# A change to a kernel

A Trainium2 kernel in raw Bass. Each change is traced through the code before it is run; then its result is given, and at the end why.

## The inputs

From the reference program:

~~~python
D_MODEL = 1024
BATCH = 1
SEQ = 512
DEPTH = 1
HEAD_DIM = 64
N_HEADS_MOBA = 8
N_HEADS_DSA = 8
ROT_DIM = HEAD_DIM // 4
ROPE_THETA = 500000.0
MOBA_BLOCK = 256
MOBA_TOPK = 3
MOBA_Q_CHUNK = 16
IDX_HEADS = 8
IDX_DIM = 64
DSA_TOPK_MAX = 256
DSA_Q_CHUNK = 64
N_GROUPS = 4
EXPERTS_PER_GROUP = 8
N_EXPERTS = N_GROUPS * EXPERTS_PER_GROUP
EXPERT_TOPK = 2
D_EXPERT = 512
MOE_ROWS = 256
PLE_DIM = 256
RMS_EPS = 1e-6
A_W = N_HEADS_MOBA * HEAD_DIM
B_W = N_HEADS_DSA * HEAD_DIM
IQ_W = IDX_HEADS * IDX_DIM
IN_SPLITS = (A_W, A_W, A_W, B_W, B_W, B_W, IQ_W, IDX_DIM, IDX_HEADS, D_MODEL, D_MODEL)
IN_COLS = sum(IN_SPLITS)
kernel_name = "hybrid_moba_dsa_hiermoe_ple"
_drawn_inputs = setup_inputs
def setup_inputs(seed: int = 0) -> dict:
    key = jax.random.key(seed)
    ks = jax.random.split(key, 20)
    f32 = jnp.float32
    nrm = lambda k, shape, fan_in: jax.random.normal(k, shape, f32) * (fan_in ** -0.5)
    gain = lambda k: 1.0 + 0.05 * jax.random.normal(k, (DEPTH, D_MODEL), f32)
    return {
        "x": jax.random.normal(ks[0], (BATCH, SEQ, D_MODEL), f32),
        "p": jax.random.normal(ks[1], (DEPTH, BATCH, SEQ, PLE_DIM), f32),
        "g_attn": gain(ks[2]),
        "w_in": nrm(ks[3], (DEPTH, D_MODEL, IN_COLS), D_MODEL),
        "w_br_a": nrm(ks[4], (DEPTH, A_W, D_MODEL), A_W),
        "w_br_b": nrm(ks[5], (DEPTH, B_W, D_MODEL), B_W),
        "w_out": nrm(ks[6], (DEPTH, D_MODEL, D_MODEL), D_MODEL),
        "g_ffn": gain(ks[7]),
        "w_grp": nrm(ks[8], (DEPTH, D_MODEL, N_GROUPS), D_MODEL),
        "b_grp": 0.01 * jax.random.normal(ks[9], (DEPTH, N_GROUPS), f32),
        "w_rt": nrm(ks[10], (DEPTH, D_MODEL, N_EXPERTS), D_MODEL),
        "b_rt": 0.01 * jax.random.normal(ks[11], (DEPTH, N_EXPERTS), f32),
        "w_gate": nrm(ks[12], (DEPTH, N_EXPERTS, D_MODEL, D_EXPERT), D_MODEL),
        "w_up": nrm(ks[13], (DEPTH, N_EXPERTS, D_MODEL, D_EXPERT), D_MODEL),
        "w_down": nrm(ks[14], (DEPTH, N_EXPERTS, D_EXPERT, D_MODEL), D_EXPERT),
        "g_ple": gain(ks[15]),
        "w_ple_gate": nrm(ks[16], (DEPTH, D_MODEL, D_MODEL), D_MODEL),
        "w_ple_proj": nrm(ks[17], (DEPTH, PLE_DIM, D_MODEL), PLE_DIM),
        "g_final": 1.0 + 0.05 * jax.random.normal(ks[18], (D_MODEL,), f32),
    }
def setup_inputs(seed=0):
    import zlib
    import numpy as np
    out = dict(_drawn_inputs(seed))
    spreads = {}
    factors = {'b_grp': 11.523, 'b_rt': 4.321, 'g_ple': 6.316}
    for name, (base, spread) in spreads.items():
        noise = np.random.default_rng([zlib.crc32(name.encode()), seed]).standard_normal(out[name].shape)
        drawn = base * np.exp(spread * noise) if base else spread * noise
        out[name] = __import__('jax').numpy.asarray(drawn.astype(out[name].dtype))
    for name, factor in factors.items():
        out[name] = (out[name] * factor).astype(out[name].dtype)
    return out
~~~

## The kernel

This version passes the check below. Parts that the changes do not touch are left out, as marked.

~~~python
import numpy as np
import concourse.bass as bass
from concourse import mybir
ALU = mybir.AluOpType
ACT = mybir.ActivationFunctionType
AX = mybir.AxisListType
F32 = mybir.dt.float32
I32 = mybir.dt.int32
F32R = mybir.dt.float32r
P = 128
S = 512
D = 1024
NT = S // P
KD = D // P
HD = 64
NH = 8
AW = NH * HD
ROT = HD // 4
HALF = ROT // 2
THETA = 500000.0
DSA_TOPK = min(256, S // 4)
NG, EPG = 4, 8
NE = NG * EPG
FE = 512
PLE = 256
EPS = 1e-6
NEG = -1.0e30
MARK = -3.0e38
CH = NT
HALF_W = 2048
RAW = 4
SPLIT = 3
AHEAD = 2
FIRST = 64
NOVER = 4 * S // (P + 1)
OOB = 1 << 20
IN_OFF = dict(qa=0, ka=AW, va=2 * AW, qb=3 * AW, kb=4 * AW, vb=5 * AW, iq=6 * AW,
              ix=7 * AW, ga=7 * AW + HD + NH, gb=7 * AW + HD + NH + D)
CONST_COLS = {}
_at = 0
for _name, _n in (("ident", P), ("before", P), ("causal", 2 * P * (NT + 1) // 2), ("cos", NT * NH * HALF),
                  ("sin", NT * NH * HALF), ("ones", P), ("desc_group", NT * NG), ("desc_expert", NT * NE),
                  ("four_e", NT * NE), ("token", NT), ("code", 1), ("limit", 1), ("places", 16)):
    CONST_COLS[_name] = (_at, _at + _n)
    _at += _n
NCONST = _at
def constants():
    c = np.zeros((P, NCONST), np.float32)
    def put(name, value):
        a, b = CONST_COLS[name]
        c[:, a:b] = np.asarray(value, np.float32).reshape(P, b - a)
# ... lines 52 to 71 left out
def attention_steps(branch):
    units = [(h, t) for h in range(NH) for t in range(NT)]
    out = []
    for u in range(len(units) + 3):
        if 2 <= u < len(units):
            out.append(("scores", branch, u))
        if 2 <= u < len(units) + 2:
            out.append(("turn_p", branch, u - 2))
        if u >= 3:
            out.append(("pv", branch, u - 3))
    return out
# ... lines 83 to 114 left out
def back_steps():
    st = [("ple_proj", n, 0) for n in range(2)]
    st += [("norm", "ple", 0)] + [("turn", "h3", c) for c in range(KD)]
    st += [("ple_gate", n, i) for n in range(2) for i in range(2)]
    st += [("norm", "final", 0)]
    return st
FRONT, BACK = front_steps(), back_steps()
WEIGHTS = ("z", "gate_a", "gate_b", "branch_a", "branch_b", "out", "ple_gate", "ple_proj")
N_EXP = 6 * NE
HALVES = [s for s in FRONT if s[0] in WEIGHTS]
N_FRONT = len(HALVES)
TAIL = [s for s in BACK if s[0] in WEIGHTS]
HALF_OF = {s: n for n, s in enumerate(HALVES)}
HALF_OF.update({s: N_FRONT + N_EXP + n for n, s in enumerate(TAIL)})
N_ALL = N_FRONT + N_EXP + len(TAIL)
LAST_OF = {"z": 1, "gate_a": 1, "gate_b": 1, "branch_a": 0, "branch_b": 0, "out": 1, "ple_gate": 1, "ple_proj": 0}
def last_half(s):
    return s[2] == (0 if s[1] == "ix" else LAST_OF[s[0]])
def place_banks():
    where, uses = {}, [0] * 8
    turns = rels = outs = 0
# ... lines 136 to 170 left out
BANK = place_banks()
GATES = [(s[0], s[1], t) for s in FRONT + BACK if s[0] in ("gate_a", "gate_b", "ple_gate") and s[2] for t in range(NT)]
BRANCHES = [(s[0], s[1], t) for s in FRONT + BACK if s[0] in ("branch_a", "branch_b", "ple_proj") for t in range(NT)]
ROPES = ["iq", "ix", "qa", "ka", "qb", "kb"]
STAGE = {name: n % 2 for n, name in enumerate(ROPES)}
SPLIT_TURNS = ("h", "oa", "ob", "merged", "h2", "h3", "p")
ROW_TURNS = ("h", "merged", "h2", "h3")
def tile_and_half(a, i):
    return (i % NT, i // NT) if a == "merged" else (i // 2, i % 2)
def raw_turn(n):
    return n % RAW, n // RAW + 1
def layer_kernel(nc, x, p, g_attn, w_in, w_br_a, w_br_b, w_out, g_ffn, w_grp, b_grp, w_rt, b_rt,
                 w_gate, w_up, w_down, g_ple, w_ple_gate, w_ple_proj, g_final, const, out):
    K = 1024
    base = (nc.sbuf_base + 31) // 32 * 32
    size = {"cst": 4 * NCONST, "raw": RAW * 8 * K, "whi": SPLIT * 8 * K, "wlo": SPLIT * 8 * K, "gain": 4 * K,
            "stage": 16 * K, "hi": 16 * K, "lo": 16 * K, "qk": 16 * K, "v": 8 * K, "rope": 4 * K, "work": 4 * K + 512,
            "o": 16 * K, "small": 12 * K, "ik": 2 * K, "misc": 6 * K}
    start = {}
    for name, n in size.items():
        start[name] = base
        base += (n + 31) // 32 * 32
    assert base <= nc.sbuf_usable_end, base
    def sb(name, region, shape, dt=F32, skip=0):
        return nc.alloc_sbuf_tensor_at(name, shape, dt, offset=start[region] + skip)
    misc_at = [0]
    def tiny(name, shape, dt=F32):
        n = 4 * int(np.prod(shape[1:]))
        at = misc_at[0]
        misc_at[0] += (n + 31) // 32 * 32
        assert misc_at[0] <= size["misc"], name
        return nc.alloc_sbuf_tensor_at(name, shape, dt, offset=start["misc"] + at)
    def sem(name):
        return nc.alloc_semaphore(name)
    cst = sb("cst", "cst", [P, NCONST])
    raw = sb("raw", "raw", [P, RAW, HALF_W])
    w_hi = sb("w_hi", "whi", [P, SPLIT, HALF_W], F32R)
    w_lo = sb("w_lo", "wlo", [P, SPLIT, HALF_W], F32R)
    gain = sb("gain", "gain", [P, D])
    stage_tok = sb("rows_tok", "stage", [P, NT, D])[:]
    stage_z = sb("z_chunks", "stage", [P, 2, NT, AW])[:]
    act_hi = sb("act_hi", "hi", [P, KD, S], F32R)
    act_lo = sb("act_lo", "lo", [P, KD, S], F32R)
    qt = sb("qt", "qk", [P, NT, S])[:]
    kt_ = sb("kt", "qk", [P, NT, S], skip=8 * K)[:]
    v_sb = sb("v", "v", [P, NT, AW])[:]
    rope_t = sb("rope_t", "rope", [P, NT, NH, 2 * ROT])
    work = sb("work", "work", [P, 9 * P])
    o_sb = {"a": sb("o_a", "o", [P, NT, AW])[:], "b": sb("o_b", "o", [P, NT, AW], skip=8 * K)[:]}
    iqt = sb("iqt", "o", [P, NT, S], skip=8 * K)[:]
    ikt = sb("ikt", "ik", [P, S])
    small = sb("small", "small", [P, 6, S])
    ot_hi = {x_: sb(f"ot_{x_}_hi", "qk", [P, NT, S], F32R, skip=8 * K * n)[:] for n, x_ in enumerate("ab")}
    ot_lo = {x_: sb(f"ot_{x_}_lo", "v", [P, NT, S], F32R, skip=8 * K * n)[:] for n, x_ in enumerate("ab")}
    xres = sb("x_after", "o", [P, NT, D])[:]
    junk0 = sb("squares", "o", [P, NT, D])[:]
    rt = sb("rt", "work", [P, 8 * NT * NE])
    xg = sb("xg", "stage", [P, 2, D])[:]
    y_sb = sb("y", "stage", [P, 2, D], skip=8 * K)[:]
    xt_hi = sb("xt_hi", "hi", [P, 2, KD, P], F32R)[:]
    xt_lo = sb("xt_lo", "hi", [P, 2, KD, P], F32R, skip=8 * K)[:]
    ht_hi = sb("ht_hi", "lo", [P, FE // P, P], F32R)[:]
    ht_lo = sb("ht_lo", "lo", [P, FE // P, P], F32R, skip=2 * K)[:]
    y_in = sb("y_in", "qk", [P, 2, 2 * D])[:]
    proj_sb = sb("ple_projected", "v", [P, 2, NT, 512])[:]
    assert size["v"] + size["rope"] + size["work"] >= 16 * K
    pin = sb("p_rows", "v", [P, NT, PLE])[:]
    pt_hi = sb("pt_hi", "v", [P, 2, S], F32R, skip=4 * K)[:]
    pt_lo = sb("pt_lo", "v", [P, 2, S], F32R, skip=8 * K)[:]
    iws = tiny("iws", [P, NT, NH])
    m8 = tiny("m8", [P, NT, 8])
    stat = tiny("stat", [P, 24])
# ... lines 243 to 262 left out
    def score(t):
        return work[:, score_at[t]:score_at[t] + (t + 1) * P]
    def turn_dst(s):
        _, a, i = s
        if a == "ix":
            return ikt[:]
        if a in ("iq", "qa", "qb", "ka", "kb"):
            return {"iq": iqt, "qa": qt, "qb": qt, "ka": kt_, "kb": kt_}[a][:, i, :]
        if a in ROW_TURNS:
            t, h = tile_and_half(a, i)
            return [v[:, 4 * h:4 * h + 4, t * P:(t + 1) * P] for v in (act_hi, act_lo)]
        hi, lo = {"oa": (ot_hi["a"], ot_lo["a"]), "ob": (ot_hi["b"], ot_lo["b"]), "p": (pt_hi, pt_lo)}[a]
        return hi[:, i, :], lo[:, i, :]
    def c(name):
        a, b = CONST_COLS[name]
        return cst[:, a:b]
    def c4(name, k):
        return c(name).rearrange("p (t k) -> p t k", k=k)
    ident = c("ident")
    psum = nc.alloc_psum_tensor("psum", [P, 8, S], F32)
    bank = [psum[:, b, :] for b in range(8)]
    h2_d = nc.dram_tensor("h2_rows", [S, D], F32, kind="Internal").ap()
    pairs_d = nc.dram_tensor("pair_rows", [2 * S, D], F32, kind="Internal").ap()
    table_d = nc.dram_tensor("slot_table", [P * NE * CH, 4], I32, kind="Internal").ap()
    bank_filled = [sem(f"bank_filled_{b}") for b in range(8)]
    bank_drained = [sem(f"bank_drained_{b}") for b in range(8)]
    raw_loaded = [sem(f"raw_loaded_{b}") for b in range(RAW)]
    hi_done, lo_done = sem("hi_done"), sem("lo_done")
    half_started = sem("half_started")
    turn_hi = sem("turn_hi")
    ix_t = sem("ix_t")
    logits_t = sem("logits_t")
    wr_split, eps_set = sem("wr_split"), sem("eps_set")
    merged_done, ple_added = sem("merged_done"), sem("ple_added")
    ident_in, const_in, x_in = sem("ident_in"), sem("const_in"), [sem(f"x_in_{t}") for t in range(NT)]
    gain_in, small_in, p_in = sem("gain_in"), sem("small_in"), sem("p_in")
# ... lines 299 to 318 left out
    def claim(pe, step):
        b, n = BANK[step]
        if n > 1:
            pe.wait_ge(bank_drained[b], n - 1)
        return bank[b]
    def filled(eng, step):
        b, n = BANK[step]
        eng.wait_ge(bank_filled[b], n)
        return bank[b]
    def drained(eng, step):
        b, n = BANK[step]
        eng.wait_ge(bank_drained[b], n)
    def tile_of(s, t):
        return (s[0], s[1], "tile", t)
    def half_view(buf, n, k):
        w = HD + NH if n == HALF_OF[("z", "ix", 0)] else HALF_W // 4
        return buf[:, 0:k * w].rearrange("p (k n) -> p k n", k=k)
    def tiles_in(s):
        return KD if s[1] == "ix" else PLE // P if s[0] == "ple_proj" else 4
    def columns_of(n):
        if n == HALF_OF[("z", "ix", 0)]:
            return KD * (HD + NH)
        return HALF_W // 2 if n in (HALF_OF[("ple_proj", 0, 0)], HALF_OF[("ple_proj", 1, 0)]) else HALF_W
    def x_turns(n_rows):
        return psum[:, 0:2, :].rearrange("p b (k s) -> p (b k) s", k=4)[:, :, 0:n_rows]
    def h_turns(n_rows):
        return bank[4].rearrange("p (k s) -> p k s", k=FE // P)[:, :, 0:n_rows]
    def split_high(act, n, i=0):
        b, turns = raw_turn(n)
        act.wait_ge(raw_loaded[b], 16 * turns + 48 * i)
        if n >= SPLIT:
            act.wait_ge(half_started, n - 1 + 12 * i)
        w = columns_of(n)
        act.copy(w_hi[:, n % SPLIT, 0:w], raw[:, b, 0:w]).then_inc(hi_done, 1)
    def split_low(dve, n, i=0):
        dve.wait_ge(hi_done, n + 1 + 12 * i)
        w = columns_of(n)
        dve.tensor_tensor(w_lo[:, n % SPLIT, 0:w], raw[:, n % RAW, 0:w], w_hi[:, n % SPLIT, 0:w].bitcast(F32),
                          ALU.subtract).then_inc(lo_done, 1)
    EXPERT_HALVES = ("up0", "up1", "gate0", "gate1", "down0", "down1")
    LAST_HALVES = ("up0", "up1", "down0", "down1")
    OVER_HALVES = ("gate0", "gate1", "up0", "up1", "down0", "down1")
    BASE_E = N_FRONT + 2
    def wait_for(eng, sem_, value):
        if not isinstance(value, int) or value > 0:
            eng.wait_ge(sem_, value)
    def unit(u):
        return u // NT, u % NT
    BR = {"a": 0, "b": 1}
    NU = NH * NT
    block = nc.Block()
    block.__enter__()
    @block.sync
    def _(sp):
        w_in_v = w_in[0].rearrange("(k p) n -> p k n", p=P)
        x_v = x[0].rearrange("(t p) d -> p t d", p=P)
        by_rows = lambda w: w.rearrange("(k p) n -> p k n", p=P)
        def load(n, src, i=0):
            if n >= RAW:
                sp.wait_ge(lo_done, n - RAW + 1 + 12 * i)
                if not isinstance(i, int):
                    sp.sem_inc(sp_steps, 1)
            w = columns_of(n)
            k = src.shape[1]
            sp.dma_start(raw[:, n % RAW, 0:w].rearrange("p (k n) -> p k n", k=k), src).then_inc(raw_loaded[n % RAW], 16)
        def source(s):
            kind, a, i = s
            if kind == "z":
                if a == "ix":
                    return w_in_v[:, :, IN_OFF[a]:IN_OFF[a] + HD + NH]
                return w_in_v[:, 4 * i:4 * i + 4, IN_OFF[a]:IN_OFF[a] + 512]
            if kind in ("gate_a", "gate_b"):
                off = IN_OFF["g" + kind[-1]] + 512 * a
                return w_in_v[:, 4 * i:4 * i + 4, off:off + 512]
            w = {"branch_a": w_br_a, "branch_b": w_br_b, "out": w_out, "ple_gate": w_ple_gate, "ple_proj": w_ple_proj}[kind]
            k = tiles_in(s)
            return by_rows(w[0])[:, k * i:k * (i + 1), a * 512:(a + 1) * 512]
# ... lines 396 to 407 left out
        def expert_source(name, e):
            what, h = name[:-1], int(name[-1])
            v = views[what][e]
            return v[:, :, h * 512:(h + 1) * 512] if what == "down" else v[:, 4 * h:4 * h + 4, :]
        def load_expert(e0, i=0):
            e = e0 + 2 * i
            names = EXPERT_HALVES if e0 != NE - 1 else LAST_HALVES
            for r, name in enumerate(names):
                load(BASE_E + 6 * e0 + r, expert_source(name, e + 1 if name.startswith("gate") else e), i)
# ... lines 417 to 425 left out
        with sp.If(n_over > 0):
            with sp.Fori(0, NOVER) as i:
                with sp.If(i < n_over):
                    sp.wait_ge(lo_done, N_FRONT + N_EXP)
                    code = sp.value_load(over[0:1, bass.ds(i, 1)], min_val=0, max_val=NE * CH - 1)
                    e = sp.snap(code // CH, min_val=0, max_val=NE - 1)
                    for r, name in enumerate(OVER_HALVES):
                        if r >= RAW:
                            sp.wait_ge(ov["lo"], 6 * i + (r - RAW + 1))
                            sp.sem_inc(sp_steps, 1)
                        if r:
# ... lines 437 to 458 left out
    def _(pe):
        def transposes(step, views):
            ps = claim(pe, step)
            for n, v in enumerate(views):
                mm = pe.transpose(ps[0:v.shape[1], n * P:(n + 1) * P], v, ident)
            mm.then_inc(bank_filled[BANK[step][0]], 1)
        def product(ps, pairs):
            for n, (a, b) in enumerate(pairs):
                mm = pe.matmul(ps, a, b, start=(n == 0), stop=(n == len(pairs) - 1))
            return mm
        def three(ps, left, right, first, last):
            ops = [(left[0], right[0]), (left[1], right[0]), (left[0], right[1])]
            mms = [pe.matmul(ps, a, b, start=first and n == 0, stop=last and n == 2) for n, (a, b) in enumerate(ops)]
            return mms[0], mms[2]
        def half_product(s, left, k0):
            n, k_n, last = HALF_OF[s], tiles_in(s), last_half(s)
            pe.wait_ge(lo_done, n + 1)
            hi, lo = half_view(w_hi[:, n % SPLIT], n, k_n), half_view(w_lo[:, n % SPLIT], n, k_n)
            w = hi.shape[2]
            for t in range(NT):
                b = BANK[tile_of(s, t)][0]
                if s[2] == 0:
                    claim(pe, tile_of(s, t))
                for k in range(k_n):
                    l_ = [v[:, k0 + k, t * P:(t + 1) * P] for v in left]
                    m0, m1 = three(bank[b][:, 0:w], l_, (hi[:, k, :], lo[:, k, :]), s[2] == 0 and k == 0,
                                   last and k == k_n - 1)
                    if t == 0 and k == 0:
                        m0.then_inc(half_started, 1)
                if last:
                    m1.then_inc(bank_filled[b], 1)
        def front_step(s):
# ... lines 491 to 493 left out
            if kind == "turn":
# ... lines 495 to 514 left out
                elif a == "p":
                    views = [pin[:, t, i * P:(i + 1) * P] for t in range(NT)]
                else:
                    views = [stage_z[:, STAGE[a], t, i * P:(i + 1) * P] for t in range(NT)]
                transposes(s, views)
            elif kind == "z":
                if s == ("z", "iq", 0):
                    for k in range(KD):
                        drained(pe, ("turn", "h", k))
                if a != "ix":
                    half_product(s, (act_hi, act_lo), 4 * i)
                    return
                n, w = HALF_OF[s], HD + NH
                pe.wait_ge(lo_done, n + 1)
                parts = [half_view(v[:, n % SPLIT], n, KD) for v in (w_hi, w_lo)]
                for k in range(KD):
                    m0, m1 = three(bank[7][0:w, :], [v[:, k, :] for v in parts], (act_hi[:, k, :], act_lo[:, k, :]),
                                   k == 0, k == KD - 1)
                    if k == 0:
                        m0.then_inc(half_started, 1)
                m1.then_inc(ix_t, 1)
            elif kind == "ix_back":
                pe.wait_ge(ix_t, 2)
                ps, w = claim(pe, s), HD + NH
# ... lines 539 to 590 left out
            elif kind == "router":
# ... lines 592 to 595 left out
                for k in range(KD):
                    _, mm = three(bank[1][0:w, :], (wr_hi[:, k, :], wr_lo[:, k, :]), (act_hi[:, k, :], act_lo[:, k, :]),
                                  k == 0, k == KD - 1)
                mm.then_inc(logits_t, 1)
                pe.wait_ge(logits_t, 2)
                ps = claim(pe, s)
                for t in range(NT):
# ... lines 603 to 625 left out
        pe.wait_ge(member_f, 1)
        pe.matmul(bank[3][:, 0:1], c("before"), over_f[:, 0:1], start=True, stop=True).then_inc(list_done, 1)
        pe.wait_ge(member_f, 2)
        pe.matmul(bank[4][0:1, 0:16], c("code"), over_f[:, 8:24], start=True, stop=True)
        pe.matmul(bank[5][0:1, 0:1], c("ones")[:, 0:1], over_f[:, 0:1], start=True, stop=True).then_inc(list_done, 1)
        def turn_rows(b, done, n_rows=FIRST):
            pe.sem_inc(pe_steps, 1)
            for k in range(KD):
                mm = pe.transpose(x_turns(n_rows)[:, k, :], xg[0:n_rows, b, k:D:KD], ident[0:n_rows, 0:n_rows])
            mm.then_inc(done, 1)
        def turn_hidden(done, n_rows=FIRST):
            pe.sem_inc(pe_steps, 1)
            for k in range(FE // P):
                mm = pe.transpose(h_turns(n_rows)[:, k, :], small[0:n_rows, 1, k * P:(k + 1) * P],
                                  ident[0:n_rows, 0:n_rows])
            mm.then_inc(done, 1)
        def expert_half(name, b, slot, started, n_rows=FIRST):
            what, h = name[:-1], int(name[-1])
            hi, lo = (v[:, slot].rearrange("p (k n) -> p k n", k=4) for v in (w_hi, w_lo))
            for k in range(4):
                if what == "down":
                    ps = bank[5 + h]
                    left = [v[:, k, 0:n_rows] for v in (ht_hi, ht_lo)]
                    first, last = k == 0, k == 3
                else:
                    ps = bank[2 if what == "gate" else 3]
                    left = [v[:, b, 4 * h + k, 0:n_rows] for v in (xt_hi, xt_lo)]
                    first, last = h == 0 and k == 0, h == 1 and k == 3
                m0, m1 = three(ps[0:n_rows, :], left, (hi[:, k, :], lo[:, k, :]), first, last)
                if k == 0:
                    m0.then_inc(started, 1)
            return m1
        def half_at(name, n, b, i=0):
            pe.wait_ge(lo_done, n + 1 + 12 * i)
            return expert_half(name, b, n % SPLIT, half_started)
        pe.wait_ge(over_list, 1)
        pe.wait_ge(gathered, 16)
        turn_rows(0, x_turned)
        pe.wait_ge(xt_done, 1)
        half_at("gate0", N_FRONT, 0)
        half_at("gate1", N_FRONT + 1, 0).then_inc(gate_done, 1)
        def expert(e0, i=0):
            e, b, n = e0 + 2 * i, e0 % 2, BASE_E + 6 * e0
            more = e0 != NE - 1
            wait_for(pe, hid_done, e)
            half_at("up0", n, b, i)
            if more:
                pe.wait_ge(gathered, 16 * e + 32)
                pe.wait_ge(xt_done, e + 1)
                turn_rows(1 - b, x_turned)
            half_at("up1", n + 1, b, i).then_inc(up_done, 1)
            if more:
                pe.wait_ge(xt_done, e + 2)
                pe.wait_ge(silu_done, e + 1)
                half_at("gate0", n + 2, 1 - b, i)
            pe.wait_ge(hid_done, e + 1)
            wait_for(pe, ht_done, e)
            turn_hidden(hid_turned)
            if more:
                half_at("gate1", n + 3, 1 - b, i).then_inc(gate_done, 1)
                n += 2
            pe.wait_ge(ht_done, e + 1)
            wait_for(pe, y_done, e)
            half_at("down0", n + 2, b, i)
            half_at("down1", n + 3, b, i).then_inc(down_done, 1)
# ... lines 691 to 696 left out
        with pe.If(n_over > 0):
            with pe.Fori(0, NOVER) as i:
                with pe.If(i < n_over):
# ... lines 700 to 703 left out
                    for r, name in enumerate(OVER_HALVES):
                        if name == "down0":
                            pe.wait_ge(ov["hid"], i + 1)
                            turn_hidden(ov["hid_turned"], P)
                            pe.wait_ge(ov["ht"], i + 1)
                        pe.wait_ge(ov["lo"], 6 * i + r + 1)
                        mm = expert_half(name, 0, r % SPLIT, ov["started"], P)
                        if r % 2:
# ... lines 712 to 718 left out
    def _(act):
# ... lines 720 to 737 left out
        def square_root(n, t):
            act.wait_ge(sumsq, NT * n + t + 1)
            act.activation(stat[:, 4 + t:5 + t], stat[:, t:t + 1], ACT.Sqrt, scale=1.0 / D, bias=eps[:, 0:1]
                           ).then_inc(root, 1)
        def step(s):
# ... lines 743 to 754 left out
            if kind == "turn":
                ps = filled(act, s)
                b = BANK[s][0]
                if a in SPLIT_TURNS:
                    if a in ROW_TURNS:
                        ps = ps.rearrange("p (k s) -> p k s", k=4)
                    act.copy(turn_dst(s)[0], ps).then_inc(turn_hi, 1)
                else:
                    act.copy(turn_dst(s), ps).then_inc(bank_drained[b], 1)
            elif kind == "z":
                if not last_half(s):
                    return
                if a == "ix":
                    act.wait_ge(ix_t, 1)
                    act.copy(small[0:HD + NH, 5, :], bank[7][0:HD + NH, :]).then_inc(ix_t, 1)
                    return
                if a in ROPES and ROPES.index(a) >= 2:
# ... lines 772 to 774 left out
                for t in range(NT):
                    tile = tile_of(s, t)
                    ps, b = filled(act, tile), BANK[tile][0]
                    if a in ("va", "vb"):
                        act.copy(v_sb[:, t, :], ps[:]).then_inc(bank_drained[b], 1)
                    else:
                        act.copy(stage_z[:, STAGE[a], t, :], ps[:]).then_inc(bank_drained[b], 1)
            elif kind == "ix_back":
                v = filled(act, s)[:, 0:NT * (HD + NH)].rearrange("p (t k) -> p t k", t=NT)
# ... lines 784 to 787 left out
            elif kind == "router":
                act.wait_ge(logits_t, 1)
                act.copy(small[0:NG + NE, 5, :], bank[1][0:NG + NE, :]).then_inc(logits_t, 1)
            elif kind in ("gate_a", "gate_b", "ple_gate"):
                if not last_half(s):
# ... lines 793 to 803 left out
            elif kind == "ple_proj" and a == 1:
                for n in range(2):
                    for t in range(NT):
                        ps, b = filled(act, (kind, n, "tile", t)), BANK[(kind, n, "tile", t)][0]
                        filled(act, (kind, 1, "tile", NT - 1))
                        act.copy(proj_sb[:, n, t, :], ps).then_inc(bank_drained[b], 1)
            elif kind == "rel":
                n = (a - 1) * NH + i
# ... lines 812 to 826 left out
            elif kind == "turn_p":
# ... lines 828 to 832 left out
                if i >= 2:
                    filled(act, ("pv", a, i - 2))
                act.copy(small[:, 4 + i % 2, 0:(t + 1) * P], ps[:, 0:(t + 1) * P]).then_inc(bank_drained[b], 1)
        act.wait_ge(eps_set, 1)
        for t in range(NT):
# ... lines 838 to 841 left out
        for s in FRONT:
# ... lines 843 to 845 left out
            if s == ("scores", "a", 0):
                filled(act, ("rel", NT - 1, NH - 1))
                act.dma_start(wr[:, :, 0:NG], w_grp[0].rearrange("(k p) n -> p k n", p=P)).then_inc(small_in, 16)
                act.dma_start(wr[:, :, NG:NG + NE], w_rt[0].rearrange("(k p) n -> p k n", p=P)).then_inc(small_in, 16)
            if s == ("turn", "oa", 0):
                act.wait_ge(small_in, 64)
                act.copy(wr_hi[:], wr[:]).then_inc(wr_split, 1)
            if s == ("out", 0, 0):
                for t in range(NT):
                    filled(act, ("branch_b", 1, "tile", t))
                act.dma_start(pin, p[0, 0].rearrange("(t p) d -> p t d", p=P)).then_inc(p_in, 16)
            if s == ("gate_a", 0, 0):
                for x_ in "ab":
                    for cc in range(NT):
                        filled(act, ("turn", "o" + x_, cc))
                act.dma_start(xres, x[0].rearrange("(t p) d -> p t d", p=P)).then_inc(x_back, 16)
            step(s)
            if s in (("turn", "h", 3), ("turn", "h", KD - 1)):
                split_high(act, 0 if s[2] == 3 else 1)
        act.wait_ge(normed, 2 * NT)
        act.dma_start(h2_d.rearrange("(t p) d -> p t d", p=P), stage_tok).then_inc(h2_out, 16)
# ... lines 867 to 872 left out
            ins = act.activation(rs_small[:, 4 * NT + NG * t:4 * NT + NG * (t + 1)], logits[:, t, 0:NG], ACT.Exp,
                                 bias=rs_small[:, t:t + 1], accum_out=rs_small[:, NT + t:NT + t + 1])
        ins.then_inc(gexp_done, 1)
        act.wait_ge(e2_done, 1)
        act.activation(rs_small[:, 3 * NT:4 * NT], rs_small[:, 2 * NT:3 * NT], ACT.Exp).then_inc(gexp_done, 1)
        act.wait_ge(table_written, 16 * 2 * NT)
        act.dma_start(table[:, 0:NE * CH, :].rearrange("p n w -> p (n w)"), table_d.rearrange("(p n) w -> p (n w)", p=P)
                      ).then_inc(table_in, 16)
        def rows_high(b, done, n_rows=FIRST):
            act.copy(xt_hi[:, b, :, 0:n_rows], x_turns(n_rows)).then_inc(done, 1)
        def silu(done, n_rows=FIRST):
            act.activation(small[0:n_rows, 0, :], bank[2][0:n_rows, :], ACT.Silu).then_inc(done, 1)
        def hidden_high(done, n_rows=FIRST):
            act.copy(ht_hi[:, :, 0:n_rows], h_turns(n_rows)).then_inc(done, 1)
        def weigh(b, done, n_rows=FIRST):
            act.activation(y_sb[0:n_rows, b], psum[0:n_rows, 5:7, :].rearrange("p b s -> p (b s)"), ACT.Copy,
                           scale=pair_of[0:n_rows, b, 2:3].bitcast(F32)).then_inc(done, 1)
        act.wait_ge(x_turned, 1)
        rows_high(0, xt_hi_done)
        split_high(act, N_FRONT + 2)
        split_high(act, N_FRONT + 3)
        act.wait_ge(gate_done, 1)
        silu(silu_done)
        def expert(e0, i=0):
            e, b, n = e0 + 2 * i, e0 % 2, BASE_E + 6 * e0
            more = e0 != NE - 1
            split_high(act, n + 2, i)
            if more:
                act.wait_ge(x_turned, e + 2)
                wait_for(act, up_done, e)
                rows_high(1 - b, xt_hi_done)
            split_high(act, n + 3, i)
            if more:
                split_high(act, n + 4, i)
            act.wait_ge(hid_turned, e + 1)
            wait_for(act, down_done, e)
            hidden_high(ht_hi_done)
            if more:
                split_high(act, n + 5, i)
                if e0 + 2 < NE:
                    split_high(act, n + 6, i)
                act.wait_ge(gate_done, e + 2)
                act.wait_ge(hid_done, e + 1)
                silu(silu_done)
                split_high(act, n + 7, i)
            act.wait_ge(down_done, e + 1)
            wait_for(act, scattered, 16 * e)
            act.wait_ge(pairs_set, e + 1)
            weigh(b, y_done)
# ... lines 922 to 928 left out
        with act.If(n_over > 0):
            with act.Fori(0, NOVER) as i:
                with act.If(i < n_over):
                    act.wait_ge(ov["turned"], i + 1)
                    rows_high(0, ov["xt_hi"], P)
                    for r, name in enumerate(OVER_HALVES):
# ... lines 935 to 940 left out
                        else:
                            act.wait_ge(half_started, N_FRONT + N_EXP)
                            act.wait_ge(down_done, NE)
                        act.copy(w_hi[:, r % SPLIT, :], raw[:, r % RAW, :]).then_inc(ov["hi"], 1)
                    act.wait_ge(ov["hid_turned"], i + 1)
                    hidden_high(ov["ht_hi"], P)
# ... lines 947 to 959 left out
    def _(dve):
        chain = [0]
        def link(ins):
            chain[0] += 1
            ins.then_inc(dve_chain, 1)
            dve.wait_ge(dve_chain, chain[0])
        def norm(n, src, t):
            dve.wait_ge(root, NT * n + t + 1)
            ms, sq, v, y, a, inv = (stat[:, 4 * k + t:4 * k + t + 1] for k in range(6))
# ... lines 969 to 978 left out
        def step(s):
# ... lines 980 to 1002 left out
            if kind == "turn":
# ... lines 1004 to 1010 left out
                ps = bank[b].rearrange("p (k s) -> p k s", k=4) if a in ROW_TURNS else bank[b]
                dve.tensor_tensor(lo, ps, hi.bitcast(F32), ALU.subtract).then_inc(bank_drained[b], 1)
            elif kind == "rel":
                t, h = a, i
# ... lines 1015 to 1087 left out
        def topk_round(r):
            if r == 0:
                dve.wait_ge(acc_done, (NT - 1) * NH)
            for t in range(1, NT):
                if r:
                    dve.wait_ge(mark_done, (NT - 1) * (r - 1) + t)
                dve.max(m8[:, t, :], score(t)).then_inc(max_done, 1)
            for t in range(1, NT):
                dve.wait_ge(max_done, (NT - 1) * r + t)
                dve.match_replace(score(t), m8[:, t, :], score(t), MARK).then_inc(mark_done, 1)
        def select():
            for t in range(1, NT):
                dve.wait_ge(mark_done, (NT - 1) * (DSA_TOPK // 8 - 1) + t)
                dve.tensor_scalar(score(t), score(t), 0.9 * MARK, NEG, ALU.is_gt, ALU.mult).then_inc(selected, 1)
            dve.wait_ge(selected, NT - 1)
        def route():
            def small_col(n):
                return rs_small[:, n * NT:(n + 1) * NT]
            def spread(v, k):
                return v.unsqueeze(2).to_broadcast([P, NT, k])
            def first_largest(dst, src, top, desc, k, tmp):
                link(dve.tensor_reduce(top, src, AX.X, ALU.max))
                link(dve.tensor_tensor(tmp, src, spread(top, k), ALU.is_equal))
                link(dve.tensor_tensor(tmp, tmp, desc, ALU.mult))
                link(dve.tensor_reduce(small_col(9), tmp, AX.X, ALU.max))
                link(dve.tensor_tensor(dst, tmp, spread(small_col(9), k), ALU.is_equal))
            def block_(n, k=NE):
                return rt[:, n * NT * NE:n * NT * NE + NT * k].rearrange("p (t k) -> p t k", t=NT)
# ... lines 1116 to 1177 left out
            dve.tensor_copy(over[0:1, 16:17], bank[5][0:1, 0:1]).then_inc(over_list, 1)
        dve.memset(eps[:], EPS).then_inc(eps_set, 1)
        dve.memset(table[:], OOB).then_inc(fill_ready, 1)
        dve.memset(rows[:], 0).then_inc(fill_ready, 1)
        norm(0, stage_tok, 0)
        for s in FRONT:
            if s == ("turn", "oa", 0):
                dve.wait_ge(wr_split, 1)
                dve.tensor_tensor(wr_lo[:], wr[:], wr_hi[:].bitcast(F32), ALU.subtract).then_inc(wr_split, 1)
            step(s)
            if s in (("turn", "h", 3), ("turn", "h", KD - 1)):
                split_low(dve, 0 if s[2] == 3 else 1)
        route()
        def rows_low(b, done, n_rows=FIRST):
            dve.tensor_tensor(xt_lo[:, b, :, 0:n_rows], x_turns(n_rows), xt_hi[:, b, :, 0:n_rows].bitcast(F32),
                              ALU.subtract).then_inc(done, 1)
        def hidden(done, n_rows=FIRST):
            dve.tensor_tensor(small[0:n_rows, 1, :], small[0:n_rows, 0, :], bank[3][0:n_rows, :], ALU.mult
                              ).then_inc(done, 1)
        def hidden_low(done, n_rows=FIRST):
            dve.tensor_tensor(ht_lo[:, :, 0:n_rows], h_turns(n_rows), ht_hi[:, :, 0:n_rows].bitcast(F32), ALU.subtract
                              ).then_inc(done, 1)
        dve.wait_ge(xt_hi_done, 1)
        rows_low(0, xt_done)
        split_low(dve, N_FRONT + 2)
        split_low(dve, N_FRONT + 3)
        def expert(e0, i=0):
            e, b, n = e0 + 2 * i, e0 % 2, BASE_E + 6 * e0
            more = e0 != NE - 1
            split_low(dve, n + 2, i)
            if more:
                dve.wait_ge(xt_hi_done, e + 2)
                rows_low(1 - b, xt_done)
            split_low(dve, n + 3, i)
            dve.wait_ge(silu_done, e + 1)
            dve.wait_ge(up_done, e + 1)
            wait_for(dve, hid_turned, e)
            hidden(hid_done)
            if more:
                split_low(dve, n + 4, i)
            dve.wait_ge(ht_hi_done, e + 1)
            hidden_low(ht_done)
            if more:
                split_low(dve, n + 5, i)
                split_low(dve, n + 6, i)
                split_low(dve, n + 7, i)
# ... lines 1224 to 1230 left out
        with dve.If(n_over > 0):
            with dve.Fori(0, NOVER) as i:
                with dve.If(i < n_over):
                    dve.wait_ge(ov["xt_hi"], i + 1)
                    rows_low(0, ov["xt"], P)
                    for r, name in enumerate(OVER_HALVES):
                        dve.wait_ge(ov["hi"], 6 * i + r + 1)
                        dve.tensor_tensor(w_lo[:, r % SPLIT, :], raw[:, r % RAW, :], w_hi[:, r % SPLIT, :].bitcast(F32),
                                          ALU.subtract).then_inc(ov["lo"], 1)
                    dve.wait_ge(ov["silu"], i + 1)
                    dve.wait_ge(ov["up"], i + 1)
                    hidden(ov["hid"], P)
                    dve.wait_ge(ov["ht_hi"], i + 1)
                    hidden_low(ov["ht"], P)
        for n in range(AHEAD):
# ... lines 1246 to 1249 left out
    def _(pool):
        chain = [0]
        def link(ins):
            chain[0] += 1
            ins.then_inc(pool_chain, 1)
            pool.wait_ge(pool_chain, chain[0])
# ... lines 1256 to 1278 left out
        for n in range(2 * NT):
            pool.indirect_dma_start(out=table_d, out_offset=bass.IndirectOffsetOnAxis(ap=dest[:, n:n + 1], axis=0),
                                    in_=rows[:, n, :], in_offset=None, bounds_check=P * NE * CH - 1,
                                    oob_is_err=False).then_inc(table_written, 16)
        def gather(b, done, n_rows=FIRST):
            pool.sem_inc(pool_steps, 1)
            pool.indirect_dma_start(out=xg[0:n_rows, b], out_offset=None, in_=h2_d,
                                    in_offset=bass.IndirectOffsetOnAxis(ap=row_of[0:n_rows, b, 0:1], axis=0),
                                    bounds_check=S - 1, oob_is_err=False).then_inc(done, 16)
        def scatter(b, done, n_rows=FIRST):
            pool.sem_inc(pool_steps, 1)
            pool.indirect_dma_start(out=pairs_d,
                                    out_offset=bass.IndirectOffsetOnAxis(ap=pair_of[0:n_rows, b, 1:2], axis=0),
                                    in_=y_sb[0:n_rows, b], in_offset=None,
                                    bounds_check=2 * S - 1, oob_is_err=False).then_inc(done, 16)
        pool.wait_ge(table_in, 16)
        for e in range(2):
            pool.tensor_copy(row_of[:, e, :], table[:, CH * e, :]).then_inc(rows_set, 1)
        for e in range(2):
# ... lines 1298 to 1300 left out
            gather(e, gathered)
        def expert(e0, i=0):
            e, b = e0 + 2 * i, e0 % 2
            if e0 != NE - 1:
                pool.wait_ge(gathered, 16 * e + 32)
                pool.tensor_copy(row_of[:, b, :].unsqueeze(1), table[:, bass.ds(CH * (e + 2), 1), :]
                                 ).then_inc(rows_set, 1)
                pool.wait_ge(rows_set, e + 3)
                pool.wait_ge(x_turned, e + 1)
                gather(b, gathered)
            wait_for(pool, scattered, 16 * e)
            pool.tensor_copy(pair_of[:, b, :].unsqueeze(1), table[:, bass.ds(CH * e, 1), :]).then_inc(pairs_set, 1)
            pool.wait_ge(pairs_set, e + 1)
            pool.wait_ge(y_done, e + 1)
            scatter(b, scattered)
# ... lines 1316 to 1338 left out
_INS = ["x", "p", "g_attn", "w_in", "w_br_a", "w_br_b", "w_out", "g_ffn", "w_grp", "b_grp", "w_rt", "b_rt",
        "w_gate", "w_up", "w_down", "g_ple", "w_ple_gate", "w_ple_proj", "g_final"]
def kernel(**inputs):
# ... lines 1342 to 1345 left out
    for name in _INS:
        a = np.ascontiguousarray(inputs[name])
        arrays[f"in_{name}"] = a
        args.append(nc.dram_tensor(f"in_{name}", a.shape, mybir.dt.from_np(a.dtype), kind="ExternalInput").ap())
    arrays["constants"] = constants()
    args.append(nc.dram_tensor("constants", (P, NCONST), F32, kind="ExternalInput").ap())
    out = nc.dram_tensor("out", (1, S, D), F32, kind="ExternalOutput").ap()
# ... lines 1353 to 1356 left out
~~~

## The check

Each version is built for the chip and then run in the instruction-level simulator with its race detector on. The run must end, and the outputs must be finite and agree with the reference within bounds. A version can fail by a data race, a semaphore race, a deadlock, NaN or inf, wrong values, a read of memory that it has not written, or a refusal by the build. The simulator fills memory that was never written with NaN and refuses most reads of bytes that still belong to an earlier tile. The race detector takes semaphore waits and drains, with what follows from them, as order. Queue order serves between TensorE's matmuls and transposes, except in the row-tile case below; on another engine it does not order a compute instruction's write after an earlier compute instruction's read, whatever the distance. It also counts as data races, when nothing orders them, two engines on one PSUM bank and 32-partition quadrant, reads included; two matmuls from different row tiles of one tiling mode into one bank and quadrant; and two Pool instructions in which different Q7 cores both read or both write the same 16 partitions, the cores being counted from each operand's start partition. A wait on an engine's compute instruction covers its earlier compute instructions. Most reads of SBUF or PSUM bytes last written under another tensor's name are refused, padding included.

## Change 1, to the kernel above

~~~diff
--- before.py
+++ after.py
@@ -28,8 +28,8 @@
 MARK = -3.0e38
 CH = NT
 HALF_W = 2048
-RAW = 4
-SPLIT = 3
+RAW, RAW_E = 4, 6
+SPLIT, SPLIT_E = 3, 4
 AHEAD = 2
 FIRST = 64
 NOVER = 4 * S // (P + 1)
@@ -178,7 +178,35 @@
 def tile_and_half(a, i):
     return (i % NT, i // NT) if a == "merged" else (i // 2, i % 2)
 def raw_turn(n):
-    return n % RAW, n // RAW + 1
+    if n < N_FRONT:
+        return n % RAW, 0, n // RAW + 1
+    m = n - N_FRONT
+    if m < N_EXP:
+        k = m % RAW_E
+        return ((N_FRONT + k) % RAW if k < RAW else k), 1, m // RAW_E + 1
+    return raw_turn(N_FRONT + (m - N_EXP) % RAW)[0], 2, (m - N_EXP) // RAW + 1
+def raw_before(n):
+    if n < N_FRONT + RAW:
+        return n - RAW
+    m = n - N_FRONT
+    if m < N_EXP:
+        return n - RAW_E
+    return N_FRONT + N_EXP - RAW_E + m - N_EXP if m < N_EXP + RAW else n - RAW
+def split_slot(n):
+    if n < N_FRONT:
+        return n % SPLIT
+    m = n - N_FRONT
+    if m < N_EXP:
+        return (N_FRONT + m % SPLIT_E) % SPLIT if m % SPLIT_E < SPLIT else SPLIT
+    return split_slot(N_FRONT + (m - N_EXP) % SPLIT)
+def split_before(n):
+    if n < N_FRONT + SPLIT:
+        return n - SPLIT
+    m = n - N_FRONT
+    if m < N_EXP:
+        return n - SPLIT_E
+    return N_FRONT + N_EXP - SPLIT_E + m - N_EXP if m < N_EXP + SPLIT else n - SPLIT
+assert N_EXP % RAW_E == 0 and N_EXP % SPLIT_E == 0 and 12 % RAW_E == 0 and 12 % SPLIT_E == 0
 def layer_kernel(nc, x, p, g_attn, w_in, w_br_a, w_br_b, w_out, g_ffn, w_grp, b_grp, w_rt, b_rt,
                  w_gate, w_up, w_down, g_ple, w_ple_gate, w_ple_proj, g_final, const, out):
     K = 1024
@@ -206,6 +234,12 @@
     raw = sb("raw", "raw", [P, RAW, HALF_W])
     w_hi = sb("w_hi", "whi", [P, SPLIT, HALF_W], F32R)
     w_lo = sb("w_lo", "wlo", [P, SPLIT, HALF_W], F32R)
+    raw_more = [sb(f"raw_more_{r}", r, [P, HALF_W]) for r in ("hi", "lo")]
+    w_hi_more = sb("w_hi_more", "qk", [P, HALF_W], F32R)
+    w_lo_more = sb("w_lo_more", "qk", [P, HALF_W], F32R, skip=8 * K)
+    raw_at = [raw[:, k, :] for k in range(RAW)] + [v[:] for v in raw_more]
+    w_hi_at = [w_hi[:, k, :] for k in range(SPLIT)] + [w_hi_more[:]]
+    w_lo_at = [w_lo[:, k, :] for k in range(SPLIT)] + [w_lo_more[:]]
     gain = sb("gain", "gain", [P, D])
     stage_tok = sb("rows_tok", "stage", [P, NT, D])[:]
     stage_z = sb("z_chunks", "stage", [P, 2, NT, AW])[:]
@@ -227,10 +261,11 @@
     rt = sb("rt", "work", [P, 8 * NT * NE])
     xg = sb("xg", "stage", [P, 2, D])[:]
     y_sb = sb("y", "stage", [P, 2, D], skip=8 * K)[:]
-    xt_hi = sb("xt_hi", "hi", [P, 2, KD, P], F32R)[:]
-    xt_lo = sb("xt_lo", "hi", [P, 2, KD, P], F32R, skip=8 * K)[:]
-    ht_hi = sb("ht_hi", "lo", [P, FE // P, P], F32R)[:]
-    ht_lo = sb("ht_lo", "lo", [P, FE // P, P], F32R, skip=2 * K)[:]
+    xt_hi = sb("xt_hi", "hi", [P, KD * P], F32R, skip=8 * K)[:]
+    xt_lo = sb("xt_lo", "hi", [P, KD * P], F32R, skip=12 * K)[:]
+    assert 2 * FIRST == P
+    ht_hi = sb("ht_hi", "lo", [P, FE // P, P], F32R, skip=8 * K)[:]
+    ht_lo = sb("ht_lo", "lo", [P, FE // P, P], F32R, skip=10 * K)[:]
     y_in = sb("y_in", "qk", [P, 2, 2 * D])[:]
     proj_sb = sb("ple_projected", "v", [P, 2, NT, 512])[:]
     assert size["v"] + size["rope"] + size["work"] >= 16 * K
@@ -286,7 +321,8 @@
     table_d = nc.dram_tensor("slot_table", [P * NE * CH, 4], I32, kind="Internal").ap()
     bank_filled = [sem(f"bank_filled_{b}") for b in range(8)]
     bank_drained = [sem(f"bank_drained_{b}") for b in range(8)]
-    raw_loaded = [sem(f"raw_loaded_{b}") for b in range(RAW)]
+    raw_loaded = [[sem(f"{phase}_loaded_{b}") for b in range(n)]
+                  for phase, n in (("front", RAW), ("expert", RAW_E), ("tail", RAW))]
     hi_done, lo_done = sem("hi_done"), sem("lo_done")
     half_started = sem("half_started")
     turn_hi = sem("turn_hi")
@@ -344,17 +380,22 @@
     def h_turns(n_rows):
         return bank[4].rearrange("p (k s) -> p k s", k=FE // P)[:, :, 0:n_rows]
     def split_high(act, n, i=0):
-        b, turns = raw_turn(n)
-        act.wait_ge(raw_loaded[b], 16 * turns + 48 * i)
-        if n >= SPLIT:
-            act.wait_ge(half_started, n - 1 + 12 * i)
+        b, group, turns = raw_turn(n)
+        act.wait_ge(raw_loaded[group][b], 16 * turns + 16 * (12 // RAW_E) * i)
+        if split_before(n) >= (0 if n < N_FRONT + SPLIT else N_FRONT):
+            act.wait_ge(half_started, split_before(n) + 2 + 12 * i)
+        elif n >= N_FRONT:
+            for t in range(NT):
+                filled(act, ("branch_b", 1, "tile", t))
         w = columns_of(n)
-        act.copy(w_hi[:, n % SPLIT, 0:w], raw[:, b, 0:w]).then_inc(hi_done, 1)
+        act.copy(w_hi_at[split_slot(n)][:, 0:w], raw_at[b][:, 0:w]).then_inc(hi_done, 1)
     def split_low(dve, n, i=0):
         dve.wait_ge(hi_done, n + 1 + 12 * i)
-        w = columns_of(n)
-        dve.tensor_tensor(w_lo[:, n % SPLIT, 0:w], raw[:, n % RAW, 0:w], w_hi[:, n % SPLIT, 0:w].bitcast(F32),
+        w, k = columns_of(n), split_slot(n)
+        dve.tensor_tensor(w_lo_at[k][:, 0:w], raw_at[raw_turn(n)[0]][:, 0:w], w_hi_at[k][:, 0:w].bitcast(F32),
                           ALU.subtract).then_inc(lo_done, 1)
+    def xt_view(v, b, n_rows):
+        return v[:, b * KD * n_rows:(b + 1) * KD * n_rows].rearrange("p (k s) -> p k s", k=KD)
     EXPERT_HALVES = ("up0", "up1", "gate0", "gate1", "down0", "down1")
     LAST_HALVES = ("up0", "up1", "down0", "down1")
     OVER_HALVES = ("gate0", "gate1", "up0", "up1", "down0", "down1")
@@ -374,13 +415,17 @@
         x_v = x[0].rearrange("(t p) d -> p t d", p=P)
         by_rows = lambda w: w.rearrange("(k p) n -> p k n", p=P)
         def load(n, src, i=0):
-            if n >= RAW:
-                sp.wait_ge(lo_done, n - RAW + 1 + 12 * i)
+            before = raw_before(n)
+            if before >= (0 if n < N_FRONT + RAW else N_FRONT):
+                sp.wait_ge(lo_done, before + 1 + 12 * i)
                 if not isinstance(i, int):
                     sp.sem_inc(sp_steps, 1)
+            elif n >= N_FRONT:
+                sp.wait_ge(logits_t, 1)
             w = columns_of(n)
             k = src.shape[1]
-            sp.dma_start(raw[:, n % RAW, 0:w].rearrange("p (k n) -> p k n", k=k), src).then_inc(raw_loaded[n % RAW], 16)
+            b, group, _ = raw_turn(n)
+            sp.dma_start(raw_at[b][:, 0:w].rearrange("p (k n) -> p k n", k=k), src).then_inc(raw_loaded[group][b], 16)
         def source(s):
             kind, a, i = s
             if kind == "z":
@@ -473,7 +518,7 @@
         def half_product(s, left, k0):
             n, k_n, last = HALF_OF[s], tiles_in(s), last_half(s)
             pe.wait_ge(lo_done, n + 1)
-            hi, lo = half_view(w_hi[:, n % SPLIT], n, k_n), half_view(w_lo[:, n % SPLIT], n, k_n)
+            hi, lo = [half_view(v[split_slot(n)], n, k_n) for v in (w_hi_at, w_lo_at)]
             w = hi.shape[2]
             for t in range(NT):
                 b = BANK[tile_of(s, t)][0]
@@ -526,7 +571,7 @@
                     return
                 n, w = HALF_OF[s], HD + NH
                 pe.wait_ge(lo_done, n + 1)
-                parts = [half_view(v[:, n % SPLIT], n, KD) for v in (w_hi, w_lo)]
+                parts = [half_view(v[split_slot(n)], n, KD) for v in (w_hi_at, w_lo_at)]
                 for k in range(KD):
                     m0, m1 = three(bank[7][0:w, :], [v[:, k, :] for v in parts], (act_hi[:, k, :], act_lo[:, k, :]),
                                    k == 0, k == KD - 1)
@@ -641,7 +686,7 @@
             mm.then_inc(done, 1)
         def expert_half(name, b, slot, started, n_rows=FIRST):
             what, h = name[:-1], int(name[-1])
-            hi, lo = (v[:, slot].rearrange("p (k n) -> p k n", k=4) for v in (w_hi, w_lo))
+            hi, lo = (v[slot].rearrange("p (k n) -> p k n", k=4) for v in (w_hi_at, w_lo_at))
             for k in range(4):
                 if what == "down":
                     ps = bank[5 + h]
@@ -649,7 +694,7 @@
                     first, last = k == 0, k == 3
                 else:
                     ps = bank[2 if what == "gate" else 3]
-                    left = [v[:, b, 4 * h + k, 0:n_rows] for v in (xt_hi, xt_lo)]
+                    left = [xt_view(v, b, n_rows)[:, 4 * h + k, :] for v in (xt_hi, xt_lo)]
                     first, last = h == 0 and k == 0, h == 1 and k == 3
                 m0, m1 = three(ps[0:n_rows, :], left, (hi[:, k, :], lo[:, k, :]), first, last)
                 if k == 0:
@@ -657,7 +702,7 @@
             return m1
         def half_at(name, n, b, i=0):
             pe.wait_ge(lo_done, n + 1 + 12 * i)
-            return expert_half(name, b, n % SPLIT, half_started)
+            return expert_half(name, b, split_slot(n), half_started)
         pe.wait_ge(over_list, 1)
         pe.wait_ge(gathered, 16)
         turn_rows(0, x_turned)
@@ -854,6 +899,9 @@
                 for t in range(NT):
                     filled(act, ("branch_b", 1, "tile", t))
                 act.dma_start(pin, p[0, 0].rearrange("(t p) d -> p t d", p=P)).then_inc(p_in, 16)
+            if s == ("router", 0, 0):
+                split_high(act, N_FRONT + 2)
+                split_high(act, N_FRONT + 3)
             if s == ("gate_a", 0, 0):
                 for x_ in "ab":
                     for cc in range(NT):
@@ -879,7 +927,7 @@
         act.dma_start(table[:, 0:NE * CH, :].rearrange("p n w -> p (n w)"), table_d.rearrange("(p n) w -> p (n w)", p=P)
                       ).then_inc(table_in, 16)
         def rows_high(b, done, n_rows=FIRST):
-            act.copy(xt_hi[:, b, :, 0:n_rows], x_turns(n_rows)).then_inc(done, 1)
+            act.copy(xt_view(xt_hi, b, n_rows), x_turns(n_rows)).then_inc(done, 1)
         def silu(done, n_rows=FIRST):
             act.activation(small[0:n_rows, 0, :], bank[2][0:n_rows, :], ACT.Silu).then_inc(done, 1)
         def hidden_high(done, n_rows=FIRST):
@@ -889,8 +937,6 @@
                            scale=pair_of[0:n_rows, b, 2:3].bitcast(F32)).then_inc(done, 1)
         act.wait_ge(x_turned, 1)
         rows_high(0, xt_hi_done)
-        split_high(act, N_FRONT + 2)
-        split_high(act, N_FRONT + 3)
         act.wait_ge(gate_done, 1)
         silu(silu_done)
         def expert(e0, i=0):
@@ -1184,12 +1230,15 @@
             if s == ("turn", "oa", 0):
                 dve.wait_ge(wr_split, 1)
                 dve.tensor_tensor(wr_lo[:], wr[:], wr_hi[:].bitcast(F32), ALU.subtract).then_inc(wr_split, 1)
+            if s == ("router", 0, 0):
+                split_low(dve, N_FRONT + 2)
+                split_low(dve, N_FRONT + 3)
             step(s)
             if s in (("turn", "h", 3), ("turn", "h", KD - 1)):
                 split_low(dve, 0 if s[2] == 3 else 1)
         route()
         def rows_low(b, done, n_rows=FIRST):
-            dve.tensor_tensor(xt_lo[:, b, :, 0:n_rows], x_turns(n_rows), xt_hi[:, b, :, 0:n_rows].bitcast(F32),
+            dve.tensor_tensor(xt_view(xt_lo, b, n_rows), x_turns(n_rows), xt_view(xt_hi, b, n_rows).bitcast(F32),
                               ALU.subtract).then_inc(done, 1)
         def hidden(done, n_rows=FIRST):
             dve.tensor_tensor(small[0:n_rows, 1, :], small[0:n_rows, 0, :], bank[3][0:n_rows, :], ALU.mult
@@ -1199,8 +1248,6 @@
                               ).then_inc(done, 1)
         dve.wait_ge(xt_hi_done, 1)
         rows_low(0, xt_done)
-        split_low(dve, N_FRONT + 2)
-        split_low(dve, N_FRONT + 3)
         def expert(e0, i=0):
             e, b, n = e0 + 2 * i, e0 % 2, BASE_E + 6 * e0
             more = e0 != NE - 1
~~~

### Trace

1. The hunks, in order.
- Constants: `RAW_E` 6 and `SPLIT_E` 4 join `RAW` 4 and `SPLIT` 3.
- Slot functions: `raw_turn` returns slot, phase and turn. `raw_before`, `split_slot` and `split_before` are new.
- Buffers: `raw_more` lies in the first 8 KiB of regions `hi` and `lo`; `w_hi_more` and `w_lo_more` lie in `qk` at 0 and 8 KiB. `xt_*` shrink to 4 KiB each at `hi`+8K and +12K; `ht_*` move to `lo`+8K and +10K.
- Semaphores: `raw_loaded` becomes three lists of 4, 6 and 4.
- `split_high`, `split_low` and `load` use the new functions and new or changed waits (`half_started`, `bank_filled` of `branch_b`, `logits_t`); `xt_view` is new.
- PE: the slot lookups and the `xt` views change.
- ACT and DVE: the splits of `N_FRONT + 2` and `N_FRONT + 3` move from after the first `rows_high`/`rows_low` to just before `step(("router", 0, 0))`.

2. Raw slots, phase change. The first two expert-phase halves are gate0 and gate1 at n = N_FRONT and N_FRONT+1; `BASE_E` is N_FRONT+2. For m = 0..3, `raw_turn` gives slot (N_FRONT+m)%4, the slot that half n-4 used, and `raw_before` gives n-4, so `load` waits for `lo_done` n-3. For m = 4 and 5 the slots are `raw_more`, `raw_before` is N_FRONT-2 or N_FRONT-1, below the threshold, so `sp.wait_ge(logits_t, 1)` runs. That increment sits on the router's last matmul, the reader of `act_hi` and `act_lo`. PE matmuls complete in program order, by the Trainium skill's TensorE page, so this covers the earlier product reads. At m = 6, `raw_before` is m = 0, the same slot. Closed.

3. Raw slots, later trips. With `12 // RAW_E` = 2, each two-expert trip adds 32 to the load count of each expert slot: twelve halves over six slots. At the tail, j = 0 has slot (N_FRONT+0)%4 and waits for the split of m = 186, where 186%6 = 0, the same slot. Closed.

4. m = 0..2 use (N_FRONT+m)%3, the slots of n-3. m = 3 uses slot 3, in `qk`, whose latest earlier holders are `ot_hi`; its wait is `filled(act, ("branch_b", 1, "tile", t))` for each t. That `branch_a` precedes `branch_b` is decided in `front_steps`, left out. m = 4 reuses m = 0's slot. At the tail, m = 188+j gives slot index j, matching `split_slot(N_FRONT + j)`. The mapping closes.

5. `xt` views. With 64 rows, b = 0 takes elements 0..511 and b = 1 takes 512..1023 of 1024 per partition. An overflow expert with 128 rows takes 0..1023 with b = 0. `xt_hi` ends at 12 KiB, `xt_lo` at 16 KiB, and `raw_more_hi` ends at 8 KiB. `ht_hi` and `ht_lo` are 2 KiB each at 8 and 10 KiB of `lo`. No overlap. All are written by ACT or DVE before the PE reads them.

6. The meaning of the count in `half_started`. `half_product` increments once at `t == 0 and k == 0`; the `ix` product increments once at `k == 0`; `expert_half` increments once per half. So half h starting brings the count to h+1. `split_high` waits for `split_before(n) + 2`, that is, until the half after the slot's previous user has started. This matches the old `n - 1` with `SPLIT` 3: (n-3)+2.

7. The moved call, `split_high(act, N_FRONT + 2)`. Here `split_before(N_FRONT + 2)`: n < N_FRONT + 3 holds, so it returns N_FRONT - 1. In `split_high` the threshold for n < N_FRONT + SPLIT is 0, and N_FRONT - 1 passes it. The wait is therefore `act.wait_ge(half_started, N_FRONT + 1)`. Can the count reach N_FRONT + 1 before the router? `HALVES` holds the N_FRONT weight halves of `FRONT`, numbered 0..N_FRONT-1. All of them together bring the count to N_FRONT. The printed z, gates, branches and out give 15 + 8 + 4 + 4 = 31 if each appears in the expected number of halves, so the wait would be 32 against 31; the comparison does not depend on that number.

8. Who makes the missing increment? The next half is N_FRONT, started by `half_at("gate0", N_FRONT, 0)`. On the PE queue that stands after the front, after `pe.wait_ge(over_list, 1)`, `pe.wait_ge(gathered, 16)` and `pe.wait_ge(xt_done, 1)`. The PE's router branch, within the front, first has `pe.wait_ge(logits_t, 2)` after its own increment to 1. The second increment is ACT's `act.copy(small[0:NG + NE, 5, :], ...)` with `.then_inc(logits_t, 1)`, in `step(("router", 0, 0))`, which ACT reaches only after the moved `split_high`.

9. Could another path break the cycle? The printed router matmuls use `_, mm = three(...)` and increment only `logits_t`. Parts of the router branch and PE lines 603 to 625 are left out. A hidden extra increment of `half_started` would make the old `n - 1` waits one too loose, and the overflow wait `half_started, N_FRONT + N_EXP` counts exactly one per half. No printed line supplies it. DVE also stops at `split_low(dve, N_FRONT + 2)`, waiting for `hi_done` N_FRONT + 3 from that ACT copy, and so never reaches `route()`, which `over_list` and the gather need. The cycle holds twice over.

10. In the old position the same wait stood after `act.wait_ge(x_turned, 1)` and `rows_high(0, xt_hi_done)`. PE then had all it needed to run gate0, so the count reached N_FRONT + 1. The move carried the split earlier, but the release of its three-slot buffer still depends on gate0 starting. `split_high(N_FRONT + 3)` would have been free there, since it waits for `branch_b`, but it stands behind the stuck one.

11. Remaining: SP stops harmlessly; its `logits_t` 1 wait is met by PE, and the loads of `raw_more` proceed. No earlier fault was found in the front, where the slot formulas reduce to the old ones.

12. Weighing. The slot maps, counts and shared regions follow through on the printed lines, with the order in `front_steps` and the number of halves unseen. The moved split demands a `half_started` value whose producer lies behind the router, and the router needs the ACT instruction behind that wait. This holds on every schedule. The forecast is a deadlock at the router step, before any expert runs.

Verdict before the run: it deadlocks (chance of passing: 3 in 100).

### Result

The version deadlocked.

~~~text
DeadlockException: Deadlock detected!
simulate(): machine quiescent with 8 timeline(s) still parked — deadlock:
  Core 0: PE waits for ACT, ACT waits for PE.
  The program has branches, so an instruction said to be still to come may never run.
  Core 0: PE is stuck at I-3147 (EventSemaphore, just before kernel.py:648): logits_t (Sem135) is 1 and must be >= 2. ACT I-4842 (TensorCopy, kernel.py:835) would add 1, but comes 4 instructions after I-4834, where ACT is stuck.
  Core 0: ACT is stuck at I-4834 (TensorCopy, kernel.py:391): half_started (Sem132) is 31 and must be >= 32. PE I-3179 (Matmult, kernel.py:516) would add 1, but comes 26 instructions after I-3147, where PE is stuck; 29 more instructions would add to it.
  Core 0: SP is stuck at I-203 (EventSemaphore, just before kernel.py:428): lo_done (Sem131) is 33 and must be >= 34. DVE I-6393 (TensorTensor, kernel.py:395) would add 1, but DVE is stuck at it; 27 more instructions would add to it.
  Core 0: DVE is stuck at I-6393 (TensorTensor, kernel.py:395): hi_done (Sem130) is 33 and must be >= 34. ACT I-4834 (TensorCopy, kernel.py:391) would add 1, but ACT is stuck at it; 27 more instructions would add to it.
  Core 0: PL is stuck at I-6965 (EventSemaphore, just after kernel.py:1314): h2_out (Sem162) is 0 and must be >= 16. ACT I-4844 (DMACopy, kernel.py:914) would add 16, but comes 5 instructions after I-4834, where ACT is stuck.
~~~

## Trying a fix

Steps 7 and 8 found this cycle: ACT's `half_started` 31 against 32 is N_FRONT + 1, owed by gate0; PE's `logits_t` 1 against 2 is owed by ACT's router copy. The repair needs proof that half N_FRONT - 1 has been read, which its own `bank_filled` gives without gate0.

~~~diff
--- before.py
+++ after.py
@@ -383,5 +383,8 @@
         b, group, turns = raw_turn(n)
         act.wait_ge(raw_loaded[group][b], 16 * turns + 16 * (12 // RAW_E) * i)
-        if split_before(n) >= (0 if n < N_FRONT + SPLIT else N_FRONT):
+        if split_before(n) == N_FRONT - 1:
+            for t in range(NT):
+                filled(act, tile_of(HALVES[-1], t))
+        elif split_before(n) >= (0 if n < N_FRONT + SPLIT else N_FRONT):
             act.wait_ge(half_started, split_before(n) + 2 + 12 * i)
         elif n >= N_FRONT:
~~~

Half N_FRONT - 1 raises `bank_filled` on the last matmul of each tile, and all its readers precede the router on PE. ACT can therefore split N_FRONT + 2 early without a stale slot, and N_FRONT + 3 follows on `branch_b`; the order of `hi_done` and `lo_done` stays. No buffer or count changes. The risk is a fault hidden so far: an unseen tensor in `qk`, or a reuse of `hi` and `lo` in the expert or tail phase. Chance of passing: 80 in 100.

The patched version passed the check.

The run confirms the cure: the wait for `half_started` 32 is gone, and both early splits stay before the router. It was not run on a chip. The forecast's "N_FRONT + 3 follows on `branch_b`" is false: `split_before` gives N_FRONT - 1 there too, so the new branch catches it, and the `branch_b` loop is no longer reached. The new wait still covers `branch_b`: `HALVES[-1]` is by its definition the last weight half of `FRONT`, so, with PE taking the steps in that order (its loop is left out), `branch_b` comes no later. That this half precedes the router rests on `front_steps`, left out, but the first message shows it: PE stood in the router with `half_started` at 31, which is N_FRONT. The last tile's wait alone would do, since PE matmuls complete in order.

## Why change 1 failed

The rule is in the code and the message: a wait hangs if its count cannot be reached without an increment that stands behind an instruction waiting, directly or through other engines, on something behind the waiter. In the original kernel the split stood after `act.wait_ge(x_turned, 1)`, past ACT's router copy, so PE could already go on to gate0. A chip would hang too (not run): the Trainium skill's page Debugging Trainium Hangs lists unsatisfiable semaphore waits as a cause.

The trace in hindsight. Steps 7 and 8 decided it, and the recounted numbers hold. Step 4 left the branch order open, and step 7 took the number of halves as expected; the message settles the latter. Step 9's doubt about a hidden extra increment of `half_started` is settled too: the count stopped at 31. The slot and buffer checks of steps 2 to 5 were not exercised past the stop, but the patched version passed with the same slots and buffers.

To carry over. When a split or load is moved earlier on its queue, find for each wait inside it which instruction makes the last needed increment, and check that neither this instruction nor anything ahead of it on its queue waits, directly or through other engines, on something behind the new position.
